# A change to a kernel

A Trainium2 kernel in raw Bass. Each change is traced through the code before it is run; then its result is given, and at the end why.

## The inputs

From the reference program:

~~~python
D_MODEL = 1024
BATCH = 1
SEQ = 512
DEPTH = 2
CHUNK = 64
N_META = 16
BLOCK_Q = 128
EPS = 1e-6
SB_HEADS = 8
SB_HEAD_DIM = D_MODEL // 16
SB_WIDTH = SB_HEADS * SB_HEAD_DIM
CONV_CH = D_MODEL // 2
CONV_K = 3
IN_COLS = 3 * SB_WIDTH + 3 * CONV_CH
POOL_WINDOWS = (2, 4, 8, 16)
POOL_CH = D_MODEL // len(POOL_WINDOWS)
PEER_HEADS = 8
PEER_NKEYS = 128
PEER_N = PEER_NKEYS * PEER_NKEYS
PEER_TOPK = 16
PEER_HALF = 128
PEER_TOKEN_BLOCK = 128
N_EVEN = (DEPTH + 1) // 2
N_ODD = DEPTH // 2
kernel_name = 'hybrid_stickbreak_conv_pool_peer_encoder'
_drawn_inputs = setup_inputs
def setup_inputs(seed: int = 0) -> dict:
    key = jax.random.key(seed)
    ks = jax.random.split(key, 16)
    f32 = jnp.float32
    nrm = lambda k, shape, scale: jax.random.normal(k, shape, f32) * scale
    gain = lambda k, shape: 1.0 + 0.02 * jax.random.normal(k, shape, f32)
    return {
        'x': nrm(ks[0], (BATCH, SEQ, D_MODEL), 1.0),
        'meta_tokens': nrm(ks[1], (N_META, D_MODEL), 1.0),
        'even_norm_g': gain(ks[2], (N_EVEN, D_MODEL)),
        'even_w_in': nrm(ks[3], (N_EVEN, D_MODEL, IN_COLS), D_MODEL ** -0.5),
        'even_q_norm_g': gain(ks[4], (N_EVEN, SB_HEAD_DIM)),
        'even_k_norm_g': gain(ks[5], (N_EVEN, SB_HEAD_DIM)),
        'even_conv_w': nrm(ks[6], (N_EVEN, CONV_K, CONV_CH), CONV_K ** -0.5),
        'even_w_out': nrm(ks[7], (N_EVEN, SB_WIDTH + CONV_CH, D_MODEL), (SB_WIDTH + CONV_CH) ** -0.5),
        'odd_norm_g': gain(ks[8], (N_ODD, D_MODEL)),
        'odd_pool_w': nrm(ks[9], (N_ODD, len(POOL_WINDOWS), POOL_CH, POOL_CH), POOL_CH ** -0.5),
        'odd_pool_scale': gain(ks[10], (N_ODD, D_MODEL)),
        'ffn_norm_g': gain(ks[11], (DEPTH, D_MODEL)),
        'peer_w_query': nrm(ks[12], (DEPTH, D_MODEL, PEER_HEADS * 2 * PEER_HALF), D_MODEL ** -0.5),
        'peer_sub_keys': nrm(ks[13], (DEPTH, 2, PEER_HEADS, PEER_NKEYS, PEER_HALF), PEER_HALF ** -0.5),
        'peer_u': nrm(ks[14], (DEPTH, PEER_N, D_MODEL), D_MODEL ** -0.5),
        'peer_v': nrm(ks[15], (DEPTH, PEER_N, D_MODEL), PEER_HEADS ** -0.5),
    }
def setup_inputs(seed=0):
    import zlib
    import numpy as np
    out = dict(_drawn_inputs(seed))
    spreads = {}
    factors = {'even_q_norm_g': 4.287,
     'even_k_norm_g': 3.897,
     'odd_norm_g': 10.816,
     'odd_pool_scale': 10.066,
     'ffn_norm_g': 2.998}
    for name, (base, spread) in spreads.items():
        noise = np.random.default_rng([zlib.crc32(name.encode()), seed]).standard_normal(out[name].shape)
        drawn = base * np.exp(spread * noise) if base else spread * noise
        out[name] = __import__('jax').numpy.asarray(drawn.astype(out[name].dtype))
    for name, factor in factors.items():
        out[name] = (out[name] * factor).astype(out[name].dtype)
    return out
~~~

## The kernel

This version passes the check below. Parts that the changes do not touch are left out, as marked.

~~~python
import itertools
import numpy as np
import concourse.bass as bass
from concourse import mybir
from contextlib import ExitStack
F32 = mybir.dt.float32
BF16 = mybir.dt.bfloat16
U32 = mybir.dt.uint32
ALU = mybir.AluOpType
ACT = mybir.ActivationFunctionType
AX = mybir.AxisListType
P = 128
# ... lines 13 to 18 left out
HEADS = 8
# ... lines 20 to 24 left out
TOPK = 16
EXPERTS = NKEYS * NKEYS
CHUNK = 16
# ... lines 28 to 67 left out
        before = [n for n in range(self.row) if ORDER[n] == self.group]
# ... lines 69 to 80 left out
def program(nc, x, x_T, x_cat, meta_tokens, mixer_small, even_w_in, even_w_out, odd_norm_g, odd_pool_w, odd_pool_scale, ffn_norm_g, peer_w_query,
# ... lines 82 to 84 left out
    with ctx:
# ... lines 86 to 96 left out
        psum = ctx.enter_context(nc.psum_tensor("psum", [P, 8, 512], F32))
# ... lines 98 to 153 left out
        sv = sb("sv", [P, LISTS, TOPK])
        si = sb("si", [P, LISTS, TOPK], U32)
        sif = sb("sif", [P, LISTS, TOPK])
        tv = sb("tv", [P, 2, TOPK])
        tpos = sb("tpos", [P, 2, TOPK], U32)
        ta = sb("ta", [P, 2, TOPK], U32)
        tb = sb("tb", [P, 2, TOPK], U32)
        ia = sb("ia", [P, 2, TOPK])
        ib = sb("ib", [P, 2, TOPK])
        iota16 = sb("iota16", [P, TOPK])
        top_s = sb("top_s", [P, P])
        top_i = sb("top_i", [P, P])
        soft = sb("soft", [P, P])
# ... lines 167 to 198 left out
        QUERY_BANK, LATE_BANK = psum[:, 4, :], psum[:, 5, :]
# ... lines 200 to 278 left out
        s_gate = sem("gates_ready")
        s_midx = sem("meta_indices_selected")
        s_gateT = sem("meta_gates_selected")
        s_mgate = sem("meta_gates_copied")
# ... lines 283 to 298 left out
        s_meta_rows = sem("meta_rows_repeated")
# ... lines 300 to 323 left out
        def score_banks(pair, heads, bank, n):
            first = score_bank(pair, heads[0], bank)
            return psum[:, first:first + len(heads), 0:n]
# ... lines 327 to 459 left out
        def expert_constants(pool):
            nc.gpsimd.iota(iota16[:, :], pattern=[[1, TOPK]], base=0, channel_multiplier=0,
# ... lines 462 to 751 left out
        def late_bank(i):
            return psum[:, 3, :] if i in (4, 6) else LATE_BANK
        BANK_FREE = {4: 2, 5: 2, 6: 3, 7: 4, 8: 6, 9: 7}
        def project_tensor(pe, i):
            t, half = PROJECTED[i // 2], i % 2
            c = slice(512 * half, 512 * half + 512)
            dst = psum[0:rows_of(t), i, :] if i < 4 else late_bank(i)
            if i >= 4:
                pe.wait_ge(s_mix, BANK_FREE[i])
                pe.wait_ge(s_read, 1)
                wait(pe, s_q, 1 if i == 5 else 0)
                pe.wait_ge(s_x[t], 16)
                nc.tensor.matmul(dst, ident[:, :], hres[:, t, c], start=True, stop=False)
            for k in range(KD):
                last = nc.tensor.matmul(dst, catT[:, k, cols_of(t)], w_out_sb[:, k, c], start=(i < 4 and k == 0), stop=(k == KD - 1))
            last.then_inc(s_proj, 1)
# ... lines 768 to 785 left out
        def take_projected(act, i):
            act.wait_ge(s_proj, i - 1)
            t, half = PROJECTED[i // 2], i % 2
            nc.scalar.copy(hres[:, t, 512 * half:512 * half + 512], late_bank(i)).then_inc(s_mix, 1)
        def mixer_scalar(act):
# ... lines 791 to 864 left out
            def meta_residual():
# ... lines 866 to 869 left out
                norm_scalar(act, 0, META, META_ROWS)
# ... lines 871 to 903 left out
        def mixer_vector(dve):
# ... lines 905 to 980 left out
            def softplus(pair, heads, segment):
# ... lines 982 to 987 left out
                def keep_causal(v, first, rows=P):
                    n = v.shape[-1]
                    mask = causal[0:rows, first:first + n].unsqueeze(1).to_broadcast([rows, len(heads), n])
# ... lines 991 to 1053 left out
            for pair in range(1, HEAD_PAIRS):
# ... lines 1055 to 1059 left out
                if pair < HEAD_PAIRS - 1:
                    copy_qk_last(pair + 1)
                    if pair == 1:
                        norm_vector(dve, 0, META, META_ROWS, 0)
# ... lines 1064 to 1066 left out
        def norm_scalar(act, job, n, src):
            wait(act, s_hb, job)
            if not (isinstance(job, int) and job < 2):
                act.wait_ge(s_qT_ps, first_piece(job) - 1)
            apart(act)
            nc.scalar.activation(squares[0:n, :], src, ACT.Square, accum_out=ss[0:n, 0:1]).then_inc(s_hsq, 1)
            act.wait_ge(s_hsq, 2 * job + 1)
            nc.scalar.activation(rstd[0:n, 0:1], ss[0:n, 0:1], ACT.Ln, scale=1.0 / D, bias=eps_col[0:n, :]).then_inc(s_hsq, 1)
            act.wait_ge(s_hsq, 2 * job + 2)
            nc.scalar.activation(rstd[0:n, 0:1], rstd[0:n, 0:1], ACT.Exp, scale=-0.5).then_inc(s_hguess, 1)
# ... lines 1077 to 1085 left out
        def norm_vector(dve, job, n, src, layer):
            dve.wait_ge(s_hguess, job + 1)
            newton(dve, Steps(dve, s_hnewton, (NEWTON + 1) * job), rstd[0:n, 0:1], ss[0:n, 0:1], D, rstd[0:n, 0:1], s_hnewton)
            dve.wait_ge(s_hnewton, (NEWTON + 1) * (job + 1))
            dve.wait_ge(s_ffng, 16 * (layer + 1))
            hb_free(dve, job)
            nc.vector.scalar_tensor_tensor(out=hb_of(job)[0:n, :], in0=src, scalar=rstd[0:n, 0:1], in1=ffn_g[0:n, :],
                                           op0=ALU.mult, op1=ALU.mult).then_inc(s_hb, 1)
            dve.wait_ge(s_hb, job + 1)
# ... lines 1095 to 1120 left out
                for g in range(BLOCKS):
                    nc.tensor.matmul(rows_for((f + 1) % 2)[BLOCK * g:BLOCK * g + BLOCK, c],
                                     ident[:, BLOCK * b:BLOCK * b + BLOCK], hb_of(job)[:, c],
                                     start=True, stop=True).then_inc(s_fill, 1)
        def start_tensor(pe, job, n, layer):
            pe.wait_ge(s_hb, job + 1)
            if isinstance(job, int) and job == 0:
                for k in range(KD):
                    last = nc.tensor.transpose(FB[:, n * k:n * k + n], hb_of(job)[0:n, P * k:P * k + P], ident[0:n, 0:n])
                last.then_inc(s_hbT_ps, 1)
                return
            pe.wait_ge(s_keys, 16 * (layer + 1))
            pe.wait_ge(s_wq, 16 * (KD - WQ_EARLY + KD * layer))
            if isinstance(job, int) and job == 2:
                pe.wait_ge(s_read, first_piece(2))
            elif not isinstance(job, int) or job > 2:
                pe.wait_ge(s_routed, first_piece(job) + 1)
            wait(pe, s_hbT, 2 * job)
            wait(pe, s_qT, first_piece(job))
            for k in range(KD):
                last = nc.tensor.transpose((FA, FB)[k // 4][:, n * (k % 4):n * (k % 4) + n], hb_of(job)[0:n, P * k:P * k + P],
                                           ident[0:n, 0:n])
            last.then_inc(s_hbT_ps, 1)
        def query_tensor(pe, piece, s, n, k0, k1, dst):
            for k in range(k0, k1):
                ins = nc.tensor.matmul(dst[0:n, :], hbT[:, k, 0:n], wq[:, k, bass.ts(s, 512)],
                                       start=(k == 0), stop=(k == KD - 1))
            if k1 == KD:
                ins.then_inc(s_q_ps, 1)
        def query_scalar(act, piece, n, src):
            act.wait_ge(s_q_ps, piece + 1)
            nc.scalar.copy(q_sb[0:n, :], src[0:n, :]).then_inc(s_q, 1)
        def queryT_tensor(pe, piece, n):
            pe.wait_ge(s_q, piece)
            apart(pe)
            for i in range(LISTS):
                last = nc.tensor.transpose(FB[:, n * i:n * i + n], q_sb[0:n, P * i:P * i + P], ident[0:n, 0:n])
            last.then_inc(s_qT_ps, 1)
        def queryT_scalar(act, piece, n):
            act.wait_ge(s_qT_ps, piece)
            nc.scalar.copy(q_T[:, :, 0:n], FB[:, 0:LISTS * n].rearrange("p (a n) -> p a n", a=LISTS)).then_inc(s_qT, 1)
        GROUPS = HEADS // 2
        def meta_queries_tensor(pe, k0, k1):
            pe.wait_ge(s_hbT, 2)
            if k0 == 0:
                pe.wait_ge(s_wq_first, 16 * WQ_EARLY)
            else:
                pe.wait_ge(s_wq, 16 * (KD - WQ_EARLY))
            for k in range(k0, k1):
                for g in range(GROUPS):
                    last = nc.tensor.matmul(FB[32 * g:32 * g + 32, :], hbT[:, k, 0:32], wq[:, k, 512 * g:512 * g + 512],
                                            start=(k == 0), stop=(k == KD - 1))
                    if k == KD - 1:
                        last.then_inc(s_meta_q_ps, 1)
        def meta_turned_tensor(pe):
            pe.wait_ge(s_meta_q, 1)
            for i in range(LISTS):
                last = nc.tensor.transpose(FB[:, P * i:P * i + P], q_sb[:, P * i:P * i + P], ident[:, :])
            last.then_inc(s_q_ps, 1)
        def meta_scores_tensor(pe):
            pe.wait_ge(s_qT, 1)
            pe.wait_ge(s_keys, 16)
            for i in range(LISTS):
                for g in range(GROUPS):
                    last = nc.tensor.matmul(FB[32 * g:32 * g + 32, P * i:P * i + P], q_T[:, i, 32 * g:32 * g + 32],
                                            keysT[:, LISTS * g + i, :], start=True, stop=True)
                    if i == LISTS - 1 and g < GROUPS - 1:
                        last.then_inc(s_spread, 1)
            last.then_inc(s_sc, 1)
        def meta_query_scalar(act):
            act.wait_ge(s_meta_q_ps, GROUPS)
            nc.scalar.copy(q_sb[:, :], FB).then_inc(s_meta_q, 1)
# ... lines 1193 to 1199 stand in the diff
            last.then_inc(done, 1)
        def meta_indices_vector(dve):
            dve.wait_ge(s_midx, 1)
            nc.vector.tensor_scalar(idxT[:, cols(0)], META_IDX, 0.0, None, ALU.add).then_inc(s_idx, 1)
        def meta_gates_vector(dve):
            dve.wait_ge(s_gateT, 1)
            nc.vector.tensor_copy(gateT[:, cols(0)], META_GATE).then_inc(s_mgate, 1)
        def meta_rows_tensor(pe):
            pe.wait_ge(s_setup, SETUP_STEPS)
            pe.wait_ge(s_hd, 1)
            for half in range(2):
                last = nc.tensor.matmul(meta_rows[:, half, :], spread[:, :], meta_hf[:, 512 * half:512 * half + 512],
                                        start=True, stop=True)
            last.then_inc(s_meta_rows, 1)
        def scores_tensor(pe, piece, s, n):
            pe.wait_ge(s_qT, piece + 1)
            for i in range(LISTS):
                lists = keysT[:, bass.ds(LISTS * s + i, 1), :].rearrange("p a k -> p (a k)")
                last = nc.tensor.matmul(FA[0:n, P * i:P * i + P], q_T[:, i, 0:n], lists, start=True, stop=True)
            last.then_inc(s_sc, 1)
        s_read = sem("key_scores_read")
        s_meta_q_ps = sem("meta_queries_multiplied")
        s_meta_q = sem("meta_queries_copied")
        s_spread = sem("meta_scores_ready")
        s_routed_in = sem("key_numbers_as_floats")
        s_onehot = sem("onehot_step")
        def topk_stages(dve, piece, s, n, meta=False):
            c = Steps(dve, s_topk, TOPK_STEPS * piece)
            e = Steps(dve, s_onehot, 8 * piece)
            r = slice(0, n)
            lists = [(FB if meta else FA)[r, P * i:P * i + P] for i in range(LISTS)]
            works = [work[r, P * i:P * i + P] for i in range(LISTS)]
            cands = [cand[r, 256 * h:256 * h + 256] for h in range(2)]
            cworks = [work[r, 256 * h:256 * h + 256] for h in range(2)]
            cand4 = cand[r, :].rearrange("p (h a b) -> p h a b", h=2, a=TOPK)
            work4 = work[r, :].rearrange("p (h a b) -> p h a b", h=2, a=TOPK)
            def best8(vals, src):
                c.settle()
                apart(dve)
                for i in range(len(src)):
                    c.did(nc.vector.max(vals[r, i, 0:8], src[i]))
            def numbers8(vals, idx, src, dst, done=None):
                c.settle()
                apart(dve)
                for i in range(len(src)):
                    c.did(nc.vector.max_index(idx[r, i, 0:8], vals[r, i, 0:8], src[i]))
                for i in range(len(src)):
                    ins = nc.vector.match_replace(dst[i], vals[r, i, 0:8], src[i], -3e38)
                    if done is not None and i == len(src) - 1:
                        ins.then_inc(done, 1)
                    else:
                        c.did(ins)
            def next8(vals, dst):
                c.settle()
                apart(dve)
                for i in range(len(dst)):
                    c.did(nc.vector.max(vals[r, i, 8:16], dst[i]))
            def next_numbers8(vals, idx, dst):
                c.settle()
                apart(dve)
                for i in range(len(dst)):
                    c.did(nc.vector.max_index(idx[r, i, 8:16], vals[r, i, 8:16], dst[i]))
            def lists_best():
                if meta:
                    dve.wait_ge(s_spread, GROUPS - 1)
                dve.wait_ge(s_sc, piece + 1)
                apart(dve)
                for i in range(LISTS):
                    c.did(nc.vector.max(sv[r, i, 0:8], lists[i]))
            def lists_numbers():
                numbers8(sv, si, lists, works, s_read)
                dve.wait_ge(s_read, piece + 1)
            def sums():
                c.settle()
                v = sv[r, :, :].rearrange("p (h a) k -> p h a k", a=2)
                for h in range(2):
                    c.did(nc.vector.tensor_tensor(cand4[:, h], v[:, h, 0, :].unsqueeze(2).to_broadcast([n, TOPK, TOPK]),
                                                  v[:, h, 1, :].unsqueeze(1).to_broadcast([n, TOPK, TOPK]), ALU.add))
                nc.vector.tensor_copy(sif[r, :, :], si[r, :, :]).then_inc(s_routed_in, 1)
            def split_places():
                c.settle()
                nc.vector.tensor_copy(top_s[r, bass.ts(s, 2 * TOPK)], tv[r, :, :].rearrange("p a b -> p (a b)"))
                c.did(nc.vector.tensor_scalar(ta[r, :, :], tpos[r, :, :], 4, None, ALU.logical_shift_right))
                c.did(nc.vector.tensor_scalar(tb[r, :, :], tpos[r, :, :], TOPK - 1, None, ALU.bitwise_and))
                c.settle()
                for src, hot in ((ta, cand4), (tb, work4)):
                    for h in range(2):
                        e.did(nc.vector.tensor_tensor(hot[:, h], src[r, h, :].unsqueeze(2).to_broadcast([n, TOPK, TOPK]),
                                                      iota16[r, :].unsqueeze(1).to_broadcast([n, TOPK, TOPK]), ALU.is_equal))
            def look_up():
                e.settle()
                dve.wait_ge(s_routed_in, piece + 1)
                for a_, hot in ((0, cand4), (1, work4)):
                    for h in range(2):
                        e.did(nc.vector.tensor_tensor(hot[:, h], hot[:, h],
                                                      sif[r, 2 * h + a_, :].unsqueeze(1).to_broadcast([n, TOPK, TOPK]), ALU.mult))
# ... lines 1296 to 1299 left out
            def number():
                c.settle()
                nc.vector.scalar_tensor_tensor(out=top_i[r, bass.ts(s, 2 * TOPK)], in0=ia[r, :, :].rearrange("p a b -> p (a b)"),
# ... lines 1303 to 1309 left out
        TOPK_STAGES = 13
        def counted(job):
            return 1 if isinstance(job, int) and job == 0 else job
        def piece_indices(dve, s):
            c = slice(2 * TOPK * s, 2 * TOPK * s + 2 * TOPK)
            nc.vector.tensor_scalar(idxT[:, c], top_i[:, c], 0.0, None, ALU.add).then_inc(s_piece, 1)
            t3 = top_s[:, c].rearrange("p (h k) -> p h k", k=TOPK)
            s3 = soft[:, c].rearrange("p (h k) -> p h k", k=TOPK)
            if s == 0:
                dve.wait_ge(s_gateT, 1)
            nc.vector.tensor_tensor(s3, t3, t3[:, :, 0:1].to_broadcast([P, 2, TOPK]), ALU.subtract).then_inc(s_plog, 1)
        def piece_exponentials(act, s):
            act.wait_ge(s_plog, s + 1)
            c = slice(2 * TOPK * s, 2 * TOPK * s + 2 * TOPK)
            nc.scalar.activation(soft[:, c], soft[:, c], ACT.Exp).then_inc(s_pexp, 1)
        def piece_gates(dve, s):
            h = slice(2 * s, 2 * s + 2)
            c = slice(2 * TOPK * s, 2 * TOPK * s + 2 * TOPK)
            s3 = soft[:, c].rearrange("p (h k) -> p h k", k=TOPK)
            dve.wait_ge(s_pexp, s + 1)
            t = Steps(dve, s_pstep, 3 * s)
            t.did(nc.vector.tensor_reduce(soft_sum[:, h], s3, AX.X, ALU.add))
            t.settle()
            t.did(nc.vector.reciprocal(soft_r[:, h], soft_sum[:, h]))
            t.settle()
            t.did(nc.vector.tensor_tensor(gateT[:, c].rearrange("p (h k) -> p h k", k=TOPK), s3,
                                          soft_r[:, h].unsqueeze(2).to_broadcast([P, 2, TOPK]), ALU.mult))
            t.settle()
        def logits_vector(dve, job, n, heads=HEADS):
            r = slice(0, n)
            dve.wait_ge(s_routed, first_piece(job + 1) + 1)
            t3 = top_s[r, 0:TOPK * heads].rearrange("p (h k) -> p h k", k=TOPK)
            s3 = soft[r, 0:TOPK * heads].rearrange("p (h k) -> p h k", k=TOPK)
            nc.vector.tensor_tensor(s3, t3, t3[:, :, 0:1].to_broadcast([n, heads, TOPK]), ALU.subtract).then_inc(s_exp_in, 1)
        def gates_vector(dve, job, n, heads=HEADS):
            r = slice(0, n)
            s3 = soft[r, 0:TOPK * heads].rearrange("p (h k) -> p h k", k=TOPK)
            dve.wait_ge(s_exp, counted(job))
            c = Steps(dve, s_tail, GATE_STEPS * (counted(job) - 1))
            c.did(nc.vector.tensor_reduce(soft_sum[r, 0:heads], s3, AX.X, ALU.add))
            c.settle()
            c.did(nc.vector.reciprocal(soft_r[r, 0:heads], soft_sum[r, 0:heads]))
            c.settle()
            nc.vector.tensor_tensor(s3, s3, soft_r[r, 0:heads].unsqueeze(2).to_broadcast([n, heads, TOPK]), ALU.mult).then_inc(s_gate, 1)
        def cols(u):
            return slice(2 * P, 2 * P + META) if isinstance(u, int) and u == 0 else bass.ds(CHUNK * ((u + 15) % 16), CHUNK)
        def tables_vector(dve, job, n, layer):
            dve.wait_ge(s_gate, counted(job))
# ... lines 1358 to 1361 left out
            nc.vector.tensor_copy(gateT[:, bass.ds(col, n)], soft[:, 0:n]).then_inc(s_gtab, 1)
            nc.vector.tensor_scalar(idxT[:, bass.ds(col, n)], top_i[:, 0:n], float(EXPERTS * layer), None,
                                    ALU.add).then_inc(s_idx, 1)
        def tail_scalar(act, job, n, heads=HEADS):
            act.wait_ge(s_exp_in, counted(job))
            nc.scalar.activation(soft[0:n, 0:TOPK * heads], soft[0:n, 0:TOPK * heads], ACT.Exp).then_inc(s_exp, 1)
# ... lines 1368 to 1464 left out
        def batch_rows(m):
            j, c, rows = BATCHES[m]
            first = CHUNK * number(j, c)
            return first + rows[0], first + rows[-1] + 1
# ... lines 1469 to 1527 left out
        def open_block(pe, j, b):
# ... lines 1529 to 1532 left out
            for n in range(PARTS):
                nc.tensor.matmul(block_part(b, n), ident[:, block_rows(b)], tile_of(j % XT)[:, part_cols(n)],
# ... lines 1535 to 1554 left out
        def staged_cells(u, table, staging):
            c = (u - 1) % TILE_CHUNKS
            col = P * ((u - 1) // TILE_CHUNKS % 2) + 2 * TOPK * (c // 2)
# ... lines 1558 to 1570 left out
        def stage_gates(act, u, par):
            j, c = (u - 1) // TILE_CHUNKS, (u - 1) % TILE_CHUNKS
            if j == 0:
                act.wait_ge(s_pstep, 3 * (c // 2 + 1))
            else:
                act.wait_ge(s_gtab, j)
            if u > 2:
                act.wait_ge(s_gmul, QUADS * (u - 1))
            for cell, entry in staged_cells(u, gateT, gate_u[par]):
                nc.scalar.copy(cell, entry).then_inc(s_gate_u, 1)
        s_gmul = sem("gated_dots_ready")
        def columns_scalar(act, j, c, hooks=()):
            u = number(j, c)
            par = 0 if j is None else (1 + c) % 2
            for i in range(CHUNK):
                b, rows = batch(j, c, i)
                m, n = QUADS * u + b, len(rows)
                if i == rows[0]:
                    act.wait_ge(s_garg, m + 1)
                    wait(act, s_weight, m)
                    if m < EARLY_BATCHES:
                        nc.scalar.activation(ge[:, 0:n], ga[:, 0:n], ACT.Exp, scale=-GELU_B).then_inc(s_gexp, 1)
                    else:
                        nc.scalar.activation(ge[:, 0:n], ga[:, 0:n], ACT.Exp, scale=-GELU_B).then_inc(s_gact, 1)
                        act.wait_ge(s_gact, 2 * (m - EARLY_BATCHES) + 1)
                        nc.scalar.activation(ge[:, 0:n], ge[:, 0:n], ACT.Ln, bias=1.0).then_inc(s_gact, 1)
                        act.wait_ge(s_gact, 2 * (m - EARLY_BATCHES) + 2)
                        nc.scalar.activation(ge[:, 0:n], ge[:, 0:n], ACT.Exp, scale=-1.0).then_inc(s_gexp, 1)
                    act.wait_ge(s_weight, m + 1)
                wait(act, s_acc, PARTS * (CHUNK * u + i + 1 - W_SLOTS))
                base = fold if j is None else block_fold
                nc.scalar.activation(w_col[:, i % W_SLOTS, 0:base.shape[-1]], base[:, :], ACT.Copy,
                                     scale=weight[par][:, i:i + 1]).then_inc(s_wcol, 1)
                at_token(hooks, i)
# ... lines 1605 to 1650 left out
        def gelu_weights(pool, m):
# ... lines 1652 to 1657 left out
            else:
                pool.wait_ge(s_mgate, 1)
# ... lines 1660 to 1668 left out
        def dots_vector(dve, j, c, hooks=()):
            u = number(j, c)
            par = 0 if j is None else (1 + c) % 2
            for i in range(CHUNK):
                at = Place(j, i if j is None else CHUNK * c + i)
                b, rows_now = batch(j, c, i)
                m = QUADS * u + b
                if i == 0 and u > 1:
                    dve.wait_ge(s_gmul, QUADS * (u - 1))
                dve.wait_ge(s_ring[at.group], 16 * (at.uses + 1))
                if j is None:
                    rows = meta_rows.rearrange("p a b -> p (a b)")
                else:
                    f = (TILE_ROWS * j + CHUNK * c + i) // RUN
                    rows = rows_for((f + 1) % 2)
                    if i % RUN == 0:
                        dve.wait_ge(s_fill, FILL_STEPS * (f + 1))
                cell = u_cell(at)
                nc.vector.scalar_tensor_tensor(out=cell, in0=cell, scalar=1.0, in1=rows,
                                               op0=ALU.mult, op1=ALU.mult, accum_out=dot[par][:, i:i + 1]).then_inc(s_dot, 1)
                if i == rows_now[0] and 1 <= m <= EARLY_BATCHES:
                    if i > 0:
                        early_weights(dve, u, m - 1, par, batch(j, c, i - 1)[1])
                    else:
                        early_weights(dve, u - 1, m - 1, 1 - par, range(CHUNK - QUAD, CHUNK))
                if i == rows_now[-1] and m < EARLY_BATCHES:
                    dve.wait_ge(s_dot, CHUNK * u + i + 1)
                    early_argument(dve, m, par, rows_now)
                at_token(hooks, i)
        def tile_of(slot, n=P):
            return hres[0:n, bass.ds(slot, 1), :].rearrange("p a d -> p (a d)")
        LAST = 2 * XT - 1
        FILL_AHEAD = 12
        TAKE_AT = 4
        def rows_for(half):
            return hd[:, bass.ds(half, 1), :].rearrange("p a d -> p (a d)")
        def of_chunk(hooks, c):
            return [(at - CHUNK * c, f) for at, f in hooks if CHUNK * c <= at < CHUNK * c + CHUNK]
        TOOK, TURNED, TURN_TOOK, SCORE, SORT = 3, 4, 7, 8, 15
        QUERIED = (7, 27, 47, 67)
        def routing_tensor(pe, job, queried=QUERIED, first=0):
            def query(p, s, k):
                def step():
                    if k == 0:
                        pe.wait_ge(s_hbT, 2 * job + 2)
                        pe.wait_ge(s_qT, p)
                    query_tensor(pe, p, s, P, k, k + 1, FB)
                return step
            def score(p, s):
                pe.wait_ge(s_read, p)
                scores_tensor(pe, p, s, P)
            hooks = []
            for n, at in enumerate(queried):
                s = first + n
                p = first_piece(job) + s
                hooks += [(at + 1 - KD + k, query(p, s, k)) for k in range(KD)]
                hooks += [(at + TURNED, lambda p=p: queryT_tensor(pe, p, P)),
                          (at + SCORE, lambda p=p, s=s: score(p, s))]
            return hooks
        def routing_scalar(act, job, queried=QUERIED, first=0):
            hooks = []
            for n, at in enumerate(queried):
                p = first_piece(job) + first + n
                hooks += [(at + TOOK, lambda p=p: query_scalar(act, p, P, FB)),
                          (at + TURN_TOOK, lambda p=p: queryT_scalar(act, p, P))]
            return hooks
        def routing_vector(dve, job, queried=QUERIED, first=0, done=None):
            hooks = []
            for n, at in enumerate(queried):
                s = first + n
                stages = topk_stages(dve, first_piece(job) + s, s, P)
                hooks += [(at + SORT + i, stages[i]) for i in range(TOPK_STAGES)]
                if done is not None:
                    hooks += [(at + SORT + TOPK_STAGES, lambda s=s: done(dve, s))]
            return hooks
        def tables_hooks(dve, job, layer, at):
            return [(at, lambda: logits_vector(dve, job, P)), (at + 3, lambda: gates_vector(dve, job, P)),
                    (at + 4, lambda: tables_vector(dve, job, P, layer))]
        def start_stages_tensor(pe, job, k, at=88):
            if k is None:
                return [(at + 10, lambda: start_tensor(pe, job, P, 0))]
            return ([(at + 4 + g, lambda g=g: pool_diff_tensor(pe, k, job, g)) for g in range(4)] +
                    [(at + 12 + g, lambda g=g: pool_mix_tensor(pe, k, g)) for g in range(4)] +
                    [(at + 26, lambda: start_tensor(pe, job, P, 1))])
        def start_stages_scalar(act, job, k, src, at=88):
            def norm():
                if k is not None:
                    act.wait_ge(s_padd, k)
                norm_scalar(act, job, P, src)
            if k is None:
                return [(at, norm), (at + 14, lambda: transposed_scalar(act, job, P))]
            return [(at, lambda: pool_norm_scalar(act, k, job, P, src)), (at + 11, lambda: pool_scalar(act, k, job)),
                    (at + 22, norm), (at + 30, lambda: transposed_scalar(act, job, P))]
        def start_stages_vector(dve, job, k, src, at=88):
            if k is None:
                return [(at + 16, lambda: norm_vector(dve, job, P, src, 0))]
# ... lines 1765 to 1771 stand in the diff
        @block.sync
        def _(sp_):
            mixer_sync(sp_)
            gain_sync(sp_, 0)
            wq_sync(sp_, 0, 0, WQ_EARLY)
            wq_sync(sp_, 0, WQ_EARLY, KD)
            keys_sync(sp_, 0)
            odd_weights_sync(sp_)
            meta_prev_sync(sp_)
            wq_sync(sp_, 1, 0, KD)
            keys_sync(sp_, 1)
            gain_sync(sp_, 1)
            for t in range(XT - 1):
                sp_.wait_ge(s_yadd, TAKEN * (XT + t + 1))
                sp_.dma_start(out[0, P * t:P * t + P, :], hres[:, t, :]).then_inc(s_out, 16)
            for pair in range(2):
                n = P // 2
                sp_.wait_ge(s_yadd, TAKEN * LAST + TAKEN // 2 * (pair + 1))
                sp_.dma_start(out[0, P * (XT - 1) + n * pair:P * (XT - 1) + n * pair + n, :],
                              hres[n * pair:n * pair + n, XT - 1, :]).then_inc(s_out, 16)
            sp_.wait_ge(s_out, 16 * (XT + 1))
        @block.gpsimd
        def _(pool):
            n = mixer_constants(pool)
            assert n == MIXER_CONSTANTS
            mixer_values(pool)
            pool.wait_ge(s_meta_rows, 1)
            gather_pool(pool, None, 0)
            def tile(j):
                for c in range(TILE_CHUNKS):
                    if j == 0 and c == EARLY_TILE_ROWS // CHUNK:
                        rows = EARLY_TILE_ROWS % CHUNK
                        gather_pool(pool, j, c, range(rows))
                        late_constants(pool)
                        gather_pool(pool, j, c, range(rows, CHUNK))
                    else:
                        gather_pool(pool, j, c)
                    if j == 1 and c < len(WINDOWS):
                        band_of_window(pool, c)
            for j in range(LAST + 1):
                tile(j)
            gelu_rest(pool)
        @block.scalar
        def _(act):
            mixer_scalar(act)
            def first_query(s):
                query_scalar(act, first_piece(1) + s, P, (LATE_BANK, QUERY_BANK)[s])
                queryT_scalar(act, first_piece(1) + s, P)
            tail_scalar(act, 0, P, 2)
            act.wait_ge(s_idx, 1)
            stage_u(act, 0, 0)
            act.wait_ge(s_mix, 2)
# ... lines 1824 to 1831 stand in the diff
                stage_u(act, 1, 1)
            def tile(j, hooks, more=True):
                if j == 0:
                    take_meta_sum(act)
                else:
                    hooks = list(hooks) + [(TAKE_AT, lambda: take_blocks(act, nc.scalar.copy, j - 1, 1))]
                hooks = list(hooks) + [(TILE_ROWS - 2 * RUN + TAKE_AT, lambda: take_blocks(act, nc.scalar.copy, j, 0))]
                for c in range(TILE_CHUNKS):
                    stage = []
                    if more or c < TILE_CHUNKS - 1:
                        def next_indices(c=c):
                            if c == TILE_CHUNKS - 1:
                                act.wait_ge(s_idx, j + 2)
                            if isinstance(j, int) and j == 0 and c % 2 and c < TILE_CHUNKS - 1:
                                act.wait_ge(s_piece, (c + 1) // 2 + 1)
                            stage_u(act, number(j, c) + 1, c % 2)
                        stage = [(0, next_indices),
                                 (8, lambda c=c: stage_gates(act, number(j, c) + 1, c % 2))]
                    columns_scalar(act, j, c, stage + of_chunk(hooks, c))
            def iteration(j, start=()):
# ... lines 1852 to 1864 stand in the diff
                 routing_scalar(act, 2, FIRST_QUERIED) + [(104, lambda: tail_scalar(act, 2, P))] +
                 start_stages_scalar(act, 3, None, tile_of(2), FIRST_START))
            iteration(1, start_stages_scalar(act, 4, None, tile_of(3)))
            iteration(2, start_stages_scalar(act, 5, 1, tile_of(0)))
            for j in range(3, LAST - 1):
                iteration(j, start_stages_scalar(act, j + 3, j - 1, tile_of(j - 2)))
            iteration(LAST - 1)
            tile(LAST, (), more=False)
            take_blocks(act, nc.scalar.copy, LAST, 1, (0, 1))
        @block.vector
        def _(dve):
            mixer_vector(dve)
            dve.wait_ge(s_iota, 1)
            nc.vector.memset(tv[:, :, :], 0.0).then_inc(s_routed, 1)
# ... lines 1879 to 1889 stand in the diff
            def tile(j, hooks):
                for c in range(TILE_CHUNKS):
                    dots_vector(dve, j, c, of_chunk(hooks, c))
            def iteration(j, layer, start=()):
                tile(j, routing_vector(dve, j + 2) + tables_hooks(dve, j + 2, layer, 96) + list(start))
# ... lines 1895 to 1907 stand in the diff
                 start_stages_vector(dve, 3, None, tile_of(2), FIRST_START) + [(122, lambda: fold_gain_vector(dve))])
            iteration(1, 0, start_stages_vector(dve, 4, None, tile_of(3)))
            iteration(2, 0, start_stages_vector(dve, 5, 1, tile_of(0)))
            for j in range(3, LAST - 1):
                iteration(j, 1, start_stages_vector(dve, j + 3, j - 1, tile_of(j - 2)))
            iteration(LAST - 1, 1)
            tile(LAST, ())
            take_blocks(dve, nc.vector.tensor_copy, LAST, 1, (2, 3))
        @block.tensor
# ... lines 1917 to 1941 stand in the diff
                                       for g in range(2, RUNS + 2 if j < LAST else RUNS)]
                for c in range(TILE_CHUNKS):
                    sums_tensor(pe, j, c, of_chunk(hooks, c))
            def iteration(j, start=()):
                tile(j, routing_tensor(pe, j + 2) + list(start))
            pe.wait_ge(s_setup, SETUP_STEPS)
            open_meta_sum(pe)
            early = routing_tensor(pe, 1, META_QUERIED, 2)
            rows = ([n // 2 for n in range(16)] + [8, 9] + [11, 12, 13, 14, 15] +
                    [CHUNK + n for n in range(4)] + [CHUNK + 5 + n for n in range(PRODUCT_STEPS)])
            assert len(rows) == 4 * PRODUCT_STEPS
            products = [(row, lambda n=n: project_step(pe, n)) for n, row in enumerate(rows)]
            meta_sums_tensor(pe, of_chunk(products, 0) + [(8, lambda: fill_tensor(pe, 0)),
                                             (CHUNK + RUN - FILL_AHEAD, lambda: fill_tensor(pe, 1))] + of_chunk(early, 0))
            tile(0, [(at - CHUNK, f) for at, f in early if at >= CHUNK] + [(at - CHUNK, f) for at, f in products if at >= CHUNK] +
                 [(15, lambda: pe.wait_ge(s_mix, 2 * XT)), (25, lambda: start_tensor(pe, 2, P, 0))] +
                 routing_tensor(pe, 2, FIRST_QUERIED) + start_stages_tensor(pe, 3, None, FIRST_START))
            iteration(1, start_stages_tensor(pe, 4, None))
            iteration(2, start_stages_tensor(pe, 5, 1))
            for j in range(3, LAST - 1):
                iteration(j, start_stages_tensor(pe, j + 3, j - 1))
            iteration(LAST - 1)
            tile(LAST, ())
_INS = ["x", "x_T", "x_cat", "meta_tokens", "mixer_small", "even_w_in", "even_w_out",
        "odd_norm_g", "odd_pool_w", "odd_pool_scale", "ffn_norm_g", "peer_w_query", "keys_T", "peer_uv", "peer_vu"]
def kernel(**inputs):
    import concourse.bacc as bacc
    from concourse.bass_utils import run_bass_kernel_spmd
    nc = bacc.Bacc("TRN2", target_bir_lowering=False, num_devices=1, dynamic_dma_scratch_size=4096)
    arrays, args = {}, []
    inputs = dict(inputs)
    keys = np.asarray(inputs["peer_sub_keys"])
    inputs["keys_T"] = keys.transpose(0, 4, 2, 1, 3).reshape(2, P, 2 * HEADS, NKEYS)
    inputs["x_cat"] = np.concatenate([inputs["meta_tokens"], inputs["x"][0]])
    inputs["x_T"] = inputs["x_cat"].T
    inputs["mixer_small"] = np.concatenate(
        [np.asarray(inputs["even_norm_g"][0]).reshape(KD, P).T] +
        [np.tile(np.asarray(inputs[name][0]), P // DH)[:, None] for name in ("even_q_norm_g", "even_k_norm_g")] +
        [np.asarray(inputs["even_conv_w"][0]).reshape(3, 4, P).transpose(2, 0, 1).reshape(P, 12)], axis=1)
    inputs["peer_uv"] = np.concatenate([inputs["peer_u"], inputs["peer_v"]], axis=2)
    inputs["peer_vu"] = np.concatenate([inputs["peer_v"], inputs["peer_u"]], axis=2)
    for name in _INS:
        a = np.ascontiguousarray(inputs[name])
        arrays[f"in_{name}"] = a
        args.append(nc.dram_tensor(f"in_{name}", a.shape, mybir.dt.from_np(a.dtype), kind="ExternalInput").ap())
    out = nc.dram_tensor("out", (1, SEQ, D), F32, kind="ExternalOutput").ap()
    program(nc, *args, out)
    r = run_bass_kernel_spmd(nc, [arrays], core_ids=[0])
    return r.results[0]["out"]
~~~

## The check

Each version is built for the chip and then run in the instruction-level simulator with its race detector on. The run must end, and the outputs must be finite and agree with the reference within bounds. A version can fail by a data race, a semaphore race, a deadlock, NaN or inf, wrong values, a read of memory that it has not written, or a refusal by the build. The simulator fills memory that was never written with NaN and refuses most reads of bytes that still belong to an earlier tile.

## Change 1, to the kernel above

~~~diff
--- before.py
+++ after.py
@@ -1193,7 +1193,7 @@
         def meta_turned_scalar(act):
             act.wait_ge(s_q_ps, 1)
             nc.scalar.copy(q_T[:, :, :], FB.rearrange("p (a n) -> p a n", a=LISTS)).then_inc(s_qT, 1)
-        META_IDX, META_GATE = QUERY_BANK[:, 0:TOPK], QUERY_BANK[:, TOPK:2 * TOPK]
+        META_IDX, META_GATE = QUERY_BANK[:, 0:TOPK], LATE_BANK[:, 0:TOPK]
         def meta_select_tensor(pe, table, dst, done):
             for e in range(2):
                 last = nc.tensor.matmul(dst, sel[:, e, :], table[:, TOPK * e:TOPK * e + TOPK], start=(e == 0), stop=(e == 1))
@@ -1765,7 +1765,8 @@
             return [(at + 8, lambda: pool_norm_vector(dve, k, P, src, job)), (at + 23, lambda: pool_vector(dve, k, src, job)),
                     (at + 30, lambda: norm_vector(dve, job, P, src, 1))]
         META_QUERIED = (13, 29)
-        SECOND_SORT = 8
+        FIRST_SORT = 4
+        SECOND_SORT = FIRST_SORT + 8
         FIRST_QUERIED = (36, 50, 64, 78)
         FIRST_START = 92
         block = ctx.enter_context(nc.Block())
@@ -1824,8 +1825,8 @@
             norm_scalar(act, 1, P, tile_of(0))
             transposed_scalar(act, 1, P)
             first_query(0)
+            first_query(1)
             take_projected(act, 4)
-            first_query(1)
             take_projected(act, 5)
             def first_indices():
                 act.wait_ge(s_piece, 1)
@@ -1852,13 +1853,13 @@
                 tile(j, routing_scalar(act, j + 2) + [(94, lambda: tail_scalar(act, j + 2, P))] + list(start))
             act.wait_ge(s_setup, SETUP_STEPS)
             early = routing_scalar(act, 1, META_QUERIED, 2)
-            columns_scalar(act, None, 0, [(4, first_indices), (5, lambda: piece_exponentials(act, 0)),
+            columns_scalar(act, None, 0, [(7, first_indices), (9, lambda: piece_exponentials(act, 0)),
                                           (5, lambda: take_projected(act, 6)), (10, lambda: take_projected(act, 7)),
-                                          (12, lambda: stage_gates(act, 1, 1))] +
+                                          (15, lambda: stage_gates(act, 1, 1))] +
                            of_chunk(early, 0))
             tile(0, [(at - CHUNK, f) for at, f in early if at >= CHUNK] +
                  [(4, lambda: take_projected(act, 8)), (14, lambda: take_projected(act, 9)),
-                  (4, lambda: piece_exponentials(act, 1)), (22, lambda: norm_scalar(act, 2, P, tile_of(1))),
+                  (8, lambda: piece_exponentials(act, 1)), (22, lambda: norm_scalar(act, 2, P, tile_of(1))),
                   (24, lambda: piece_exponentials(act, 2)), (28, lambda: transposed_scalar(act, 2, P)),
                   (30, lambda: pool_norm_scalar(act, 0, 3, META, META_ROWS)),
                   (40, lambda: piece_exponentials(act, 3))] +
@@ -1879,11 +1880,11 @@
             dve.wait_ge(s_routed, 1)
             for stage in topk_stages(dve, 0, 0, P, meta=True):
                 stage()
-            dve.wait_ge(s_meta_rows, 1)
             logits_vector(dve, 0, P, 2)
+            gates_vector(dve, 0, P, 2)
             dve.wait_ge(s_v_in, HEAD_PAIRS)
             meta_indices_vector(dve)
-            gates_vector(dve, 0, P, 2)
+            meta_gates_vector(dve)
             add_projected(dve, 2)
             add_projected(dve, 3)
             norm_vector(dve, 1, P, tile_of(0), 0)
@@ -1895,13 +1896,13 @@
             dve.wait_ge(s_meta_rows, 1)
             first = topk_stages(dve, first_piece(1), 0, P)
             second = topk_stages(dve, first_piece(1) + 1, 1, P)
-            early = ([(i // 2, first[i]) for i in range(TOPK_STAGES)] + [(7, lambda: piece_indices(dve, 0))] +
+            early = ([(FIRST_SORT + i // 2, first[i]) for i in range(TOPK_STAGES)] + [(FIRST_SORT + 7, lambda: piece_indices(dve, 0))] +
                      [(SECOND_SORT + i, second[i]) for i in range(TOPK_STAGES)] +
                      [(SECOND_SORT + TOPK_STAGES, lambda: piece_indices(dve, 1))] +
                      routing_vector(dve, 1, META_QUERIED, 2, piece_indices))
-            dots_vector(dve, None, 0, [(0, lambda: meta_gates_vector(dve))] + of_chunk(early, 0) + [(11, lambda: piece_gates(dve, 0))])
+            dots_vector(dve, None, 0, of_chunk(early, 0) + [(15, lambda: piece_gates(dve, 0))])
             tile(0, [(at - CHUNK, f) for at, f in early if at >= CHUNK] +
-                 [(9, lambda: piece_gates(dve, 1)), (28, lambda: norm_vector(dve, 2, P, tile_of(1), 0)),
+                 [(13, lambda: piece_gates(dve, 1)), (28, lambda: norm_vector(dve, 2, P, tile_of(1), 0)),
                   (32, lambda: piece_gates(dve, 2)), (37, lambda: pool_norm_vector(dve, 0, META, META_ROWS)),
                   (47, lambda: piece_gates(dve, 3))] +
                  routing_vector(dve, 2, FIRST_QUERIED) + tables_hooks(dve, 2, 0, 107) +
@@ -1917,25 +1918,24 @@
         def _(pe):
             mixer_tensor(pe)
             project_tensor(pe, 2)
-            meta_rows_tensor(pe)
+            project_tensor(pe, 3)
             pe.wait_ge(s_routed, 2)
             meta_select_tensor(pe, top_i, META_IDX, s_midx)
-            project_tensor(pe, 3)
-            project_tensor(pe, 4)
+            pe.wait_ge(s_gate, 1)
+            meta_select_tensor(pe, soft, META_GATE, s_gateT)
+            meta_rows_tensor(pe)
             start_tensor(pe, 1, P, 0)
             pe.wait_ge(s_hbT, 4)
             def first_query(s):
                 query_tensor(pe, first_piece(1) + s, s, P, 0, KD, (LATE_BANK, QUERY_BANK)[s])
-                if s == 0:
-                    pe.wait_ge(s_gate, 1)
-                    meta_select_tensor(pe, soft, META_GATE, s_gateT)
                 queryT_tensor(pe, first_piece(1) + s, P)
                 pe.wait_ge(s_read, first_piece(1) + s)
                 scores_tensor(pe, first_piece(1) + s, s, P)
+            pe.wait_ge(s_mgate, 1)
             first_query(0)
             pe.wait_ge(s_idx, 1)
-            pe.wait_ge(s_mgate, 1)
             first_query(1)
+            project_tensor(pe, 4)
             project_tensor(pe, 5)
             def tile(j, hooks):
                 hooks = list(hooks) + [(RUN * g - FILL_AHEAD, lambda g=g: fill_tensor(pe, RUNS * j + g))
~~~

### Trace

1. Hunks in order.
   - H1: META_GATE moves from `QUERY_BANK[:, TOPK:2 * TOPK]` (bank 4) to `LATE_BANK[:, 0:TOPK]` (bank 5).
   - H2: FIRST_SORT = 4 is new; SECOND_SORT goes from 8 to 12.
   - H3 (ACT): `first_query(1)` now precedes `take_projected(act, 4)`.
   - H4 (ACT): hook rows in the meta chunk and tile 0 move later (4→7, 5→9, 12→15; 4→8).
   - H5 (DVE): `wait_ge(s_meta_rows, 1)` before the logits is removed; `gates_vector(0)` moves up; `meta_gates_vector` follows the indices.
   - H6 (DVE): the first sort goes from rows 0 to 6 to rows 4 to 10, `piece_indices(0)` 7→11, `piece_gates(0)` 11→15, `piece_gates(1)` 9→13; the `meta_gates_vector` hook is dropped.
   - H7 (PE): order is now project 2, project 3, index select, wait s_gate, gate select, meta_rows, start 1, wait s_mgate, query 0, wait s_idx, query 1, project 4, project 5.

2. H1: can the query of piece 1 overwrite META_GATE before it is copied? Query 0 writes LATE_BANK. PE now has `pe.wait_ge(s_mgate, 1)` before `first_query(0)`, and s_mgate is incremented by the copy out of META_GATE in `meta_gates_vector`, itself behind `wait_ge(s_gateT, 1)`. META_IDX in bank 4 is read by `meta_indices_vector`, which increments s_idx, and PE waits `s_idx` before query 1 writes QUERY_BANK. The two matmuls of a select start with `start=(e == 0)`, so old data in the columns is overwritten. Mixer users of bank 5 are in left-out lines. The bytes are ordered on the printed lines.

3. H5 and the PE head: does the early gate work form a cycle?
   - DVE runs the meta top-k, then `logits_vector(0)` increments s_exp_in.
   - ACT's first action after its mixer is `tail_scalar(act, 0, P, 2)`, which increments s_exp.
   - DVE `gates_vector` then increments s_gate, which PE awaits after the index select.
   - PE's wait s_routed 2 is met by the meta top-k. `meta_indices_vector` needs s_midx, issued by PE before its s_gate wait; `meta_gates_vector` needs s_gateT, issued right after.
   - `add_projected` 2 and 3 have project 2 and 3 ahead of all this on PE.

   This chain runs to the end. The dropped s_meta_rows wait still stands at the printed `dve.wait_ge(s_meta_rows, 1)` ahead of the dots, and that is where DVE reads meta_rows.

4. H3 and H7 by counts. The meta pass leaves s_q_ps 1, s_qT 1, s_read 1.
   - Piece 1: the query brings s_q_ps to 2, the ACT copy s_q to 1, the transposes s_qT_ps to 1, the ACT copy s_qT to 2; PE waits s_read ≥ 1 (held) and scores.
   - Piece 2: the query brings s_q_ps to 3, s_q reaches 2, s_qT_ps 2, s_qT 3. ACT finishes `first_query(1)`.
   - PE then reaches `pe.wait_ge(s_read, first_piece(1) + s)`, which is s_read ≥ 2.
   - ACT reaches `take_projected(act, 4)`: `act.wait_ge(s_proj, i - 1)`, s_proj ≥ 3.

   Projects 2 and 3 give 2 of these, and project 4 the third, which fits `i - 1` with each printed project counting one. Project 4 now stands after `first_query(1)` on PE. So ACT is parked until s_read reaches 2.

5. Who brings s_read to 2? Stage `lists_numbers` of piece 1: `numbers8(sv, si, lists, works, s_read)`. It belongs to `first`, hooked at `FIRST_SORT + i // 2`. Stages 0 and 1 therefore sit at row 4 of `dots_vector(dve, None, 0, ...)`; before the change they sat at row 0. The list order of the stages is in left-out lines, but none can run before row 4, since every hook of `first` starts there.

6. Does DVE get through rows 0 to 4 without ACT? Rows 0 to 3 need only the gathered rows (`s_ring`) and meta_rows. At row 3, the last of batch 0, `early_argument(dve, 0, ...)` is issued. At row 4 the code runs in this order: the dot, then
   `if i == rows_now[0] and 1 <= m <= EARLY_BATCHES:` → `early_weights(dve, u, m - 1, ...)`, and only at the end `at_token(hooks, i)`.
   With batches of four rows (CHUNK is 16; the names QUAD, QUADS and `range(CHUNK - QUAD, CHUNK)` point to 4, though the definition is left out), row 4 opens batch m = 1, so `early_weights` for batch 0 comes before the sort hooks.

7. What does `early_weights` for batch 0 need? Its body is left out. The ACT side shows the contract: for `m < EARLY_BATCHES`, ACT computes `ge = Exp(-GELU_B * ga)` and increments s_gexp, then does `act.wait_ge(s_weight, m + 1)`. The remaining reciprocal work on ge must therefore be done elsewhere, and it needs s_gexp ≥ 1. That Exp is at i = 0 of `columns_scalar(act, None, 0, ...)`, which ACT issues only after `take_projected(act, 4)` and `take_projected(act, 5)`.

8. Closing the loop:
   - DVE at row 4 waits in early_weights for the Exp of batch 0;
   - ACT waits at take_projected 4 for s_proj 3;
   - PE has project 4 behind `first_query(1)` and waits there for s_read 2;
   - s_read 2 is a DVE hook at row 4, behind early_weights on the same in-order queue.

   Could GpSimd break it? It only gathers at this point and increments neither s_read nor s_proj. Could PE issue project 4 past its wait? The Trainium skill's TensorE page limits reordering to LDWEIGHTS pulled ahead of in-flight matmuls; matmuls stay in program order, and a wait on its own stands in the instruction stream. The loop stays closed.

9. Comparison with the order before: there too ACT needed project 5 before its columns, and project 5 stood behind s_read 2. But `first[0]` and `first[1]` were hooked at row 0, before any batch boundary, so DVE gave s_read 2 without ACT. Moving the sort by four rows puts it exactly at the first boundary, after the early_weights call. If QUAD were 8, the boundary would be row 8 and the loop would be open; this is the one unprinted constant that matters.

10. Remaining places, briefly.
   - `first_indices` at row 7 waits s_piece 1, given at DVE row 11. ACT's hooks at row 7 come while it serves batch 1 (rows 4 to 7). DVE at row 8 needs only the Exp of batch 1, issued at ACT row 4, so that spacing is sound.
   - Piece_gates 0 at row 15 needs s_pexp, issued at ACT row 9 in batch 2; DVE row 12 needs only ACT row 8. It holds.
   - The second sort at rows 12 to 24 needs scores of piece 2, which PE gives after s_read 2; it is downstream of the loop.

11. Weighing: buffers and banks are ordered on the printed lines. The only fault found is the four-engine-queue cycle of step 8, three queues deep (DVE, ACT, PE), met on every schedule given four-row batches. The forecast is a hang in the meta chunk, at row 4 of the dots.

Verdict before the run: it deadlocks (chance of passing: 8 in 100).

### Result

The version deadlocked.

~~~text
DeadlockException: Deadlock detected!
simulate(): machine quiescent with 9 timeline(s) still parked — deadlock:
  Core 0: PE waits for DVE, DVE waits for ACT, ACT waits for PE.
  Core 0: PE is stuck at I-23310 (EventSemaphore, just before kernel.py:1218): key_scores_read (Sem235) is 1 and must be >= 2. DVE I-17288 (MatchReplace, kernel.py:1247) would add 1, but comes 17 instructions after I-17267, where DVE is stuck; 31 more instructions would add to it.
  Core 0: DVE is stuck at I-17267 (TensorScalarPtr, kernel.py:1630): gelu_exponential_ready (Sem226) is 0 and must be >= 1. ACT I-10940 (Activation, kernel.py:1592) would add 1, but comes 3 instructions after I-10935, where ACT is stuck; 264 more instructions would add to it.
  Core 0: ACT is stuck at I-10935 (TensorCopy, kernel.py:789): out_projected (Sem172) is 2 and must be >= 3. PE I-23326 (Matmult, kernel.py:766) would add 1, but comes 14 instructions after I-23310, where PE is stuck; 5 more instructions would add to it.
  Core 0: PL is stuck at I-274 (EventSemaphore, just before kernel.py:1455): slot_summed (Sem229) is 0 and must be >= 4. PE I-23347 (Matmult, kernel.py:1516) would add 1, but comes 31 instructions after I-23310, where PE is stuck; 4159 more instructions would add to it.
  Core 0: SP is stuck at I-101 (DMACopy, kernel.py:423):
~~~

## Trying a fix

Step 8 found this cycle. PE needs `key_scores_read` 2, due from DVE at line 1247; DVE needs `gelu_exponential_ready` 1 at line 1630; ACT needs `out_projected` 3 at line 789. `FIRST_SORT = 4` set it off; `s_read` must reach 2 before row 4's `early_weights`.

~~~diff
--- before.py
+++ after.py
@@ -1766,5 +1766,5 @@
                     (at + 30, lambda: norm_vector(dve, job, P, src, 1))]
         META_QUERIED = (13, 29)
-        FIRST_SORT = 4
+        FIRST_SORT = 3
         SECOND_SORT = FIRST_SORT + 8
         FIRST_QUERIED = (36, 50, 64, 78)
~~~

Stages 0 and 1 now run at the end of row 3, needing only the scores of piece 1, so PE passes to projects 4 and 5 and ACT reaches its Exp. The second sort starts at row 11 and `piece_indices(1)` moves to row 24, before the next sort at 28. ACT's row 7 wait is met at DVE row 10. The risk left is the ring depth or a bank user in left-out lines, which the deadlock hid. Chance of passing: 83 in 100.

The patched version passed the check.

The run confirms that `FIRST_SORT = 3` breaks the wait loop and that no later fault fails the check; no chip ran the patched version. It cures the fault without a new wait, and gives up one of the four rows of delay for both sorts. "`s_read` must reach 2 before row 4's `early_weights`" is too strong: projects 4 and 5 ahead of `first_query(1)` would likely also do, untested. Row 4 rested on the left-out batch size.

## Why change 1 failed

On in-order queues, an increment behind a wait that needs that same increment, through other queues, can never come. Before the change, the first two hooks of `first` ran at row 0, ahead of any batch boundary, so DVE brought `s_read` to 2 before it had to wait for ACT's Exp of batch 0. A chip would hang too: the Trainium skill's PSUM page makes the ScalarE and VectorE queues strict FIFO, and its hang page lists unsatisfiable waits as a cause.

The trace in hindsight. The forecast before change 1 was right. Steps 4 to 8 decided it.

Step 9 is false in calling QUAD "the one unprinted constant that matters": the guard `1 <= m <= EARLY_BATCHES` makes EARLY_BATCHES matter as well, and its value is left out. Step 11's "four-engine-queue cycle" is false: the loop has three engines, PE, DVE and ACT; PL waits on PE outside it.

Steps 6 and 7 rested on left-out lines: the batch size and the body of `early_weights`. The failing run settles the wait in that body. It prints no row, but the patched version passes with the sort at row 3, which fits a boundary at row 4.

To carry over. When hooks on in-order engine queues are moved to later rows, or an instruction is moved behind a wait, follow each wait to its producer and list what that producer's queue must pass first, including calls that run before the hooks in the same row.
